# Per-head schedule across the engines: fills moved earlier, key-norm epsilon add moved to ScalarE, weight-split work regrouped on GpSimd

A Trainium2 kernel in raw Bass, reviewed for correctness before it was run.

## The reference

~~~python
import math
import jax, jax.numpy as jnp
from jax import lax
import numpy as np
D_MODEL = 1024
BATCH = 1
SEQ = 2048
DEPTH = 1
CHUNK = 64
RMS_EPS = 1e-6
GDN_HEADS = 8
GDN_DK = 128
GDN_DV = 128
GDN_CONV = 4
SWA_HEADS = 16
SWA_KV_HEADS = 2
SWA_HEAD_DIM = 64
SWA_WINDOW = 128
SWA_BAND_CHUNKS = SWA_WINDOW // CHUNK
REL_BUCKETS = 32
REL_MAX_DIST = 128
GDN_QK_W = GDN_HEADS * GDN_DK
GDN_V_W = GDN_HEADS * GDN_DV
GDN_CONV_CH = 2 * GDN_QK_W + GDN_V_W
SWA_Q_W = SWA_HEADS * SWA_HEAD_DIM
SWA_KV_W = SWA_KV_HEADS * SWA_HEAD_DIM
IN_SPLITS = (GDN_QK_W, GDN_QK_W, GDN_V_W, GDN_HEADS, GDN_HEADS, GDN_V_W,
             SWA_Q_W, SWA_KV_W, SWA_KV_W, SWA_Q_W, D_MODEL, D_MODEL)
D_IN = sum(IN_SPLITS)
SPLIT_POINTS = tuple(int(v) for v in np.cumsum(IN_SPLITS)[:-1])
kernel_name = "hybrid_gdn_swa_sink_gated_merge"
def rms_norm(x, w):
    xf = x.astype(jnp.float32)
    y = xf * lax.rsqrt(jnp.mean(xf * xf, axis=-1, keepdims=True) + RMS_EPS)
    return (y * w.astype(jnp.float32)).astype(x.dtype)
def l2_normalize(x):
    xf = x.astype(jnp.float32)
    return (xf * lax.rsqrt(jnp.sum(xf * xf, axis=-1, keepdims=True) + 1e-6)).astype(x.dtype)
def causal_depthwise_conv(x, w):
    K = w.shape[0]
    T = x.shape[1]
    xp = jnp.pad(x, ((0, 0), (K - 1, 0), (0, 0)))
    return sum(xp[:, k:k + T] * w[k] for k in range(K))
def t5_relative_bucket(rel):
    nb = REL_BUCKETS // 2
    ret = (rel > 0).astype(np.int32) * nb
    n = np.abs(rel)
    max_exact = nb // 2
    large = max_exact + (np.log(np.maximum(n, 1) / max_exact) / math.log(REL_MAX_DIST / max_exact)
                         * (nb - max_exact)).astype(np.int32)
    large = np.minimum(large, nb - 1)
    return (ret + np.where(n < max_exact, n, large)).astype(np.int32)
def banded_relative_bias(rel_table):
    S = SWA_BAND_CHUNKS * CHUNK
    q_pos = np.arange(CHUNK)[:, None]
    k_pos = np.arange(S)[None, :] - (SWA_BAND_CHUNKS - 1) * CHUNK
    buckets = t5_relative_bucket(k_pos - q_pos)
    return jnp.transpose(rel_table[buckets], (2, 0, 1))
def gated_delta_rule(q, k, v, g, beta):
    out_dtype = v.dtype
    B, T, H, dk = q.shape
    dv = v.shape[-1]
    NC = T // CHUNK
    f32 = jnp.float32
    q = q.astype(f32) * (dk ** -0.5)
    k = k.astype(f32)
    v = v.astype(f32)
    def vec_chunks(a):
        return a.reshape(B, NC, CHUNK, H, a.shape[-1]).transpose(1, 0, 3, 2, 4)
    def scal_chunks(a):
        return a.astype(f32).reshape(B, NC, CHUNK, H).transpose(1, 0, 3, 2)
    qc, kc, vc = vec_chunks(q), vec_chunks(k), vec_chunks(v)
    gc = jnp.cumsum(scal_chunks(g), axis=-1)
    bc = scal_chunks(beta)
    lower = np.tril(np.ones((CHUNK, CHUNK), dtype=bool))
    strict = np.tril(np.ones((CHUNK, CHUNK), dtype=bool), -1)
    decay = jnp.exp(jnp.where(lower, gc[..., :, None] - gc[..., None, :], -jnp.inf))
    kb = kc * bc[..., None]
    vb = vc * bc[..., None]
    n_mat = jnp.where(strict, -jnp.einsum('nbhid,nbhjd->nbhij', kb, kc) * decay, 0.0)
    t_mat = jnp.eye(CHUNK, dtype=f32) + n_mat
    p_mat = n_mat
    for _ in range(int(math.log2(CHUNK)) - 1):
        p_mat = jnp.einsum('nbhij,nbhjk->nbhik', p_mat, p_mat)
        t_mat = t_mat + jnp.einsum('nbhij,nbhjk->nbhik', t_mat, p_mat)
    u = jnp.einsum('nbhij,nbhjd->nbhid', t_mat, vb)
    w = jnp.einsum('nbhij,nbhjd->nbhid', t_mat, kb * jnp.exp(gc)[..., None])
    qk = jnp.einsum('nbhid,nbhjd->nbhij', qc, kc) * decay
    qg = qc * jnp.exp(gc)[..., None]
    g_last = gc[..., -1]
    kd = kc * jnp.exp(g_last[..., None] - gc)[..., None]
    def step(state, inp):
        u_i, w_i, qk_i, qg_i, kd_i, gl_i = inp
        v_new = u_i - jnp.einsum('bhcd,bhde->bhce', w_i, state)
        o_i = jnp.einsum('bhcd,bhde->bhce', qg_i, state) + jnp.einsum('bhij,bhje->bhie', qk_i, v_new)
        state = state * jnp.exp(gl_i)[..., None, None] + jnp.einsum('bhcd,bhce->bhde', kd_i, v_new)
        return state, o_i
    s0 = jnp.zeros((B, H, dk, dv), f32)
    _, o = lax.scan(step, s0, (u, w, qk, qg, kd, g_last))
    return o.transpose(1, 0, 3, 2, 4).reshape(B, T, H, dv).astype(out_dtype)
def band_keys(a, n_chunks):
    parts = []
    for j in range(SWA_BAND_CHUNKS - 1, -1, -1):
        parts.append(jnp.pad(a, ((0, 0), (j, 0), (0, 0), (0, 0), (0, 0)))[:, :n_chunks])
    return jnp.concatenate(parts, axis=2)
def swa_sink_attention(q, k, v, sinks, bias):
    B, T, Hq, D = q.shape
    Hkv = k.shape[2]
    G = Hq // Hkv
    NC = T // CHUNK
    S = SWA_BAND_CHUNKS * CHUNK
    qc = q.reshape(B, NC, CHUNK, Hkv, G, D)
    kb = band_keys(k.reshape(B, NC, CHUNK, Hkv, D), NC)
    vb = band_keys(v.reshape(B, NC, CHUNK, Hkv, D), NC)
    logits = jnp.einsum('bnqhgd,bnshd->bnhgqs', qc, kb).astype(jnp.float32) * (D ** -0.5)
    logits = logits + bias.astype(jnp.float32).reshape(Hkv, G, CHUNK, S)
    key_chunk = np.arange(NC)[:, None] - (SWA_BAND_CHUNKS - 1) + np.arange(S)[None, :] // CHUNK
    valid = key_chunk >= 0
    logits = jnp.where(valid[None, :, None, None, None, :], logits, -jnp.inf)
    sink = sinks.astype(jnp.float32).reshape(Hkv, G)[None, None, :, :, None, None]
    m = jnp.maximum(jnp.max(logits, axis=-1, keepdims=True), sink)
    p = jnp.exp(logits - m)
    probs = p / (jnp.sum(p, axis=-1, keepdims=True) + jnp.exp(sink - m))
    o = jnp.einsum('bnhgqs,bnshd->bnqhgd', probs.astype(v.dtype), vb)
    return o.reshape(B, T, Hq, D)
def hybrid_layer(x, norm_w, w_in, conv_w, a_log, dt_bias, gdn_norm_w, attn_sinks,
                 w_o_a, w_o_b, w_out, pos_bias):
    B, T, _ = x.shape
    h = rms_norm(x, norm_w)
    z = h @ w_in
    (qa, ka, va, b_a, a_a, za, qb, kb, vb, zb, gate_a, gate_b) = jnp.split(z, SPLIT_POINTS, axis=-1)
    qkv = jax.nn.silu(causal_depthwise_conv(jnp.concatenate([qa, ka, va], axis=-1), conv_w))
    qa, ka, va = jnp.split(qkv, (GDN_QK_W, 2 * GDN_QK_W), axis=-1)
    qa = l2_normalize(qa.reshape(B, T, GDN_HEADS, GDN_DK))
    ka = l2_normalize(ka.reshape(B, T, GDN_HEADS, GDN_DK))
    va = va.reshape(B, T, GDN_HEADS, GDN_DV)
    beta = jax.nn.sigmoid(b_a.astype(jnp.float32))
    g = -jnp.exp(a_log.astype(jnp.float32)) * jax.nn.softplus(a_a.astype(jnp.float32) + dt_bias.astype(jnp.float32))
    oa = gated_delta_rule(qa, ka, va, g, beta)
    oa = rms_norm(oa, gdn_norm_w) * jax.nn.silu(za.reshape(B, T, GDN_HEADS, GDN_DV))
    ya = oa.reshape(B, T, GDN_V_W) @ w_o_a
    ob = swa_sink_attention(qb.reshape(B, T, SWA_HEADS, SWA_HEAD_DIM),
                            kb.reshape(B, T, SWA_KV_HEADS, SWA_HEAD_DIM),
                            vb.reshape(B, T, SWA_KV_HEADS, SWA_HEAD_DIM),
                            attn_sinks, pos_bias)
    ob = ob.reshape(B, T, SWA_Q_W) * jax.nn.silu(zb)
    yb = ob @ w_o_b
    merged = jax.nn.sigmoid(gate_a) * ya + jax.nn.sigmoid(gate_b) * yb
    return x + merged @ w_out
def setup_inputs(seed: int = 0) -> dict:
    key = jax.random.key(seed)
    ks = jax.random.split(key, 14)
    f32 = jnp.float32
    nrm = jax.random.normal
    x = nrm(ks[0], (BATCH, SEQ, D_MODEL), f32)
    norm_w = 1.0 + 0.02 * nrm(ks[1], (DEPTH, D_MODEL), f32)
    w_in = nrm(ks[2], (DEPTH, D_MODEL, D_IN), f32) * D_MODEL ** -0.5
    conv_w = nrm(ks[3], (DEPTH, GDN_CONV, GDN_CONV_CH), f32) * GDN_CONV ** -0.5
    a_log = jnp.log(jax.random.uniform(ks[4], (DEPTH, GDN_HEADS), f32, minval=1.0, maxval=16.0))
    dt = jnp.exp(jax.random.uniform(ks[5], (DEPTH, GDN_HEADS), f32,
                                    minval=math.log(1e-3), maxval=math.log(1e-1)))
    dt_bias = dt + jnp.log(-jnp.expm1(-dt))
    gdn_norm_w = 1.0 + 0.02 * nrm(ks[6], (DEPTH, GDN_DV), f32)
    attn_sinks = nrm(ks[7], (DEPTH, SWA_HEADS), f32)
    w_o_a = nrm(ks[8], (DEPTH, GDN_V_W, D_MODEL), f32) * GDN_V_W ** -0.5
    w_o_b = nrm(ks[9], (DEPTH, SWA_Q_W, D_MODEL), f32) * SWA_Q_W ** -0.5
    w_out = nrm(ks[10], (DEPTH, D_MODEL, D_MODEL), f32) * D_MODEL ** -0.5
    rel_bias = 0.5 * nrm(ks[11], (REL_BUCKETS, SWA_HEADS), f32)
    final_norm_w = 1.0 + 0.02 * nrm(ks[12], (D_MODEL,), f32)
    return {"x": x, "norm_w": norm_w, "w_in": w_in, "conv_w": conv_w, "a_log": a_log,
            "dt_bias": dt_bias, "gdn_norm_w": gdn_norm_w, "attn_sinks": attn_sinks,
            "w_o_a": w_o_a, "w_o_b": w_o_b, "w_out": w_out, "rel_bias": rel_bias,
            "final_norm_w": final_norm_w}
def reference(x, norm_w, w_in, conv_w, a_log, dt_bias, gdn_norm_w, attn_sinks,
              w_o_a, w_o_b, w_out, rel_bias, final_norm_w):
    pos_bias = banded_relative_bias(rel_bias)
    for layer in range(DEPTH):
        x = hybrid_layer(x, norm_w[layer], w_in[layer], conv_w[layer], a_log[layer], dt_bias[layer],
                         gdn_norm_w[layer], attn_sinks[layer], w_o_a[layer], w_o_b[layer],
                         w_out[layer], pos_bias)
    return rms_norm(x, final_norm_w)
_drawn_inputs = setup_inputs
def setup_inputs(seed=0):
    import zlib
    import numpy as np
    out = dict(_drawn_inputs(seed))
    spreads = {}
    factors = {'norm_w': 4.999, 'gdn_norm_w': 8.0, 'attn_sinks': 8.0, 'final_norm_w': 2.887}
    for name, (base, spread) in spreads.items():
        noise = np.random.default_rng([zlib.crc32(name.encode()), seed]).standard_normal(out[name].shape)
        drawn = base * np.exp(spread * noise) if base else spread * noise
        out[name] = __import__('jax').numpy.asarray(drawn.astype(out[name].dtype))
    for name, factor in factors.items():
        out[name] = (out[name] * factor).astype(out[name].dtype)
    return out
~~~

## The kernel before

This version passed the check below.

Parts that the change does not touch are left out, as marked.

~~~python
from contextlib import ExitStack
import numpy as np
import concourse.bass as bass
from concourse import mybir
P = 128
D = 1024
KT = D // P
SEQ = 2048
TB = 512
NB = SEQ // TB
NT = TB // P
H = 8
CH = 64
NC = TB // CH
DH = 64
CONV = 4
TILE = KT * P
EPS = 1e-6
NEG = -3.0e38
BL = 32
LEVELS = 4
HEAD_TILES = 6
PRO_TILES = 2
GATE_TILES = 2 * KT
OUT_TILES = 8
FILL_GATES = 6
SLOTS = 3
F32 = mybir.dt.float32
F32R = mybir.dt.float32r
ALU = mybir.AluOpType
ACT = mybir.ActivationFunctionType
AX = mybir.AxisListType.X
IDENT, UPTO, AFTER, NEGSTRICT, ONES, HALF_UPTO, HALF_REST, MASKED = range(8)
G, BETA, EGC, EGL, ETAIL = range(5)
def tile_uses():
    uses = [("pro", 0, i) for i in range(PRO_TILES)]
    for b in range(NB):
        uses += [("head", b, i) for i in range(H * HEAD_TILES)]
        uses += [("gate", b, i) for i in range(GATE_TILES)]
        uses += [("ya", b, i) for i in range(KT)]
        uses += [("yb", b, i) for i in range(KT)]
# ... lines 42 to 45 left out
USES = tile_uses()
USE = {use: n for n, use in enumerate(USES)}
WEIGHTS = list(dict.fromkeys((kind, i) for kind, _, i in USES))
WEIGHT = [WEIGHTS.index((kind, i)) for kind, _, i in USES]
TILES = len(WEIGHTS)
FRESH = [WEIGHT.index(f) == n for n, f in enumerate(WEIGHT)]
GEMM = [sum(kind != "out" for kind, _, _ in USES[:n]) for n in range(len(USES))]
# ... lines 53 to 56 left out
def saves(n):
    return sum(FRESH[m] for m in range(n % SLOTS, n + 1, SLOTS))
def loads(n):
    return sum(not FRESH[m] for m in range(n % SLOTS, n + 1, SLOTS))
def read_steps(n1, t):
    return (n1 - 1) * NT + t + 1 - min(n1, H)
# ... lines 63 to 83 left out
def build_program(nc, x, w_tiles, w_ba, norm_w, gdn_norm_w, decay_bias, step_const, bias, final_w, masks, saved, sum_rows, out):
    with ExitStack() as ctx:
        def sb(name, shape, dt=F32):
            return ctx.enter_context(nc.sbuf_tensor(name, shape, dt))
        def sem(name, n=None):
            if n is None:
                return ctx.enter_context(nc.semaphore(name))
            return [ctx.enter_context(nc.semaphore(f"{name}{i}")) for i in range(n)]
# ... lines 92 to 98 left out
        ba_w = sb("ba_w", [P, KT, 4 * H], F32R)
        w_sl = sb("w_sl", [P, SLOTS, 2, TILE], F32R)
        area1 = sb("area1", [P, 7 * TB])
        area2 = sb("area2", [P, 15 * TB])
# ... lines 103 to 134 left out
        sty = sb("sty", [P, 16])
        ssq = sb("ssq", [P, 2, NT])
        ssk = sb("ssk", [P, NT])
        rk = sb("rk", [P, NT])
        qo = sb("qo", [P, 2, NT])
# ... lines 140 to 161 left out
        HALVES = ((0, CH), (CH, P))
        BLOCKS = tuple(slice(r, r + BL) for r in range(0, P, BL))
        CORNERS = ((BLOCKS[0], BLOCKS[1]), (BLOCKS[2], BLOCKS[3]))
# ... lines 165 to 195 left out
        bank = [ctx.enter_context(nc.psum_tensor(f"bank{i}", [P, TB], F32)) for i in range(6)]
        last_banks = ctx.enter_context(nc.psum_tensor("last_banks", [P, 2, TB], F32))
# ... lines 198 to 207 left out
        lo_ready = sem("lo_ready")
        w_saved = sem("w_saved", SLOTS)
        w_in = sem("w_in", SLOTS)
        tile_done = sem("tile_done")
        z_read = sem("z_read", 2)
# ... lines 213 to 252 left out
        qk_done = sem("qk_done")
        ssq_ready = sem("ssq_ready", 2)
        ssk_ready = sem("ssk_ready")
        rk_ready = sem("rk_ready")
        oa_high = sem("oa_high")
# ... lines 258 to 292 left out
        exp_ready = sem("exp_ready", 2)
        prob_ready = sem("prob_ready", 2)
        prt_done = sem("prt_done", 2)
        pts_ready = sem("pts_ready", 2)
# ... lines 297 to 319 left out
        DVE_PRO, DVE_HEAD, DVE_PROJ, ACT_PRO = 11, 20, 10, 3
# ... lines 321 to 325 left out
        def _(sp):
# ... lines 327 to 334 left out
            for n in range(len(USES)):
                s, f = n % SLOTS, WEIGHT[n]
                if FRESH[n]:
                    sp.wait_ge(lo_ready, f + 1)
# ... lines 339 to 341 left out
                else:
                    if FRESH[n - SLOTS]:
                        sp.wait_ge(w_saved[s], 16 * saves(n - SLOTS))
                    first = WEIGHT.index(f)
                    sp.wait_ge(w_saved[first % SLOTS], 16 * saves(first))
                    sp.wait_ge(tile_done, n - SLOTS + 1)
                    sp.dma_start(w_sl[:, s, :, :].rearrange("p a n -> p (a n)").bitcast(F32), saved[f]).then_inc(w_in[s], 16)
            for t in range(NT):
# ... lines 350 to 354 left out
        def _(pool):
            pool.memset(kb[:, :], 0.0).then_inc(zeroed, 1)
            pool.memset(vb[:, :], 0.0).then_inc(zeroed, 1)
            pool.memset(qbd[:, :, :], 0.0).then_inc(zeroed, 1)
            pool.memset(hist[:, :, :, :], 0.0).then_inc(zeroed, 1)
            pool.memset(half[:, :], -0.5).then_inc(zeroed, 1)
            pool.wait_ge(zeroed, 5)
            def low_part(n):
                f, s = WEIGHT[n], n % SLOTS
                pool.wait_ge(hi_ready, f + 1)
                pool.tensor_tensor(w_sl[:, s, 1, :], w_raw[:, f % 2, :], w_sl[:, s, 0, :].bitcast(F32),
                                   ALU.subtract).then_inc(lo_ready, 1)
            fresh = iter([n for n in range(len(USES)) if FRESH[n]])
            def low(count):
                for _ in range(count):
                    for n in [next(fresh, None)]:
                        if n is not None:
                            low_part(n)
            def power(dst, src, n, src_ready, value, ready):
                pool.wait_ge(src_ready, value)
                pool.tensor_tensor(dst, src, half[:, 0:n], ALU.pow).then_inc(ready, 1)
            def decays(h, n1):
                pool.wait_ge(row_moved, row_moves(n1))
                pool.wait_ge(ecums, 2 * ((n1 - 1) // H + 1))
                after(pool, dec_ready, n1 - 1)
                pool.tensor_tensor(exponent[:, :, :].rearrange("p t (a c) -> p t a c", a=2),
                                   sums_row[:, :, :].rearrange("p t (a c) -> p t a c", a=2),
                                   sums_at[:, :, :, h, None].rearrange("p a t o -> p t a o").to_broadcast([P, NT, 2, CH]),
                                   ALU.subtract).then_inc(row_read, 1)
                pool.wait_ge(row_read, n1)
                pool.tensor_tensor(exponent[:, :, :], exponent[:, :, :], mk[:, MASKED:MASKED + 1, :].to_broadcast([P, NT, P]),
                                   ALU.add).then_inc(gup_ready, 1)
            def head(h, n1, last):
                power(rk[:, :], ssk[:, :], NT, ssk_ready, n1, rk_ready)
                low(2)
                if not last:
                    pool.wait_ge(nmx_ready[1], n1)
                    decays(h + 1, n1 + 1)
                low(2)
                power(rqo[:, :, :].rearrange("p a t -> p (a t)"), qo[:, :, :].rearrange("p a t -> p (a t)"), 2 * NT,
                      qo_ready, n1, rqo_ready)
                low(2)
            power(st4[:, 4:8], st4[:, 8:12], NT, x_mean, 1, x_rstd)
            pool.wait_ge(x_diag, 1)
            low(1)
            pool.wait_ge(h_lo, KT)
            low(SLOTS - 1)
            pool.wait_ge(const_in, 16 * 4)
            low(HEAD_TILES - 1)
            for b in range(NB):
                after(pool, y_stored, b * 16)
                decays(0, b * H + 1)
                if b == 0:
                    low(SLOTS)
                for h in range(H):
                    head(h, b * H + h + 1, h == H - 1)
                low(GATE_TILES - FILL_GATES - SLOTS - 1)
                if b + 1 < NB:
                    power(st4[:, 4:8], st4[:, 8:12], NT, x_mean, b + 2, x_rstd)
                if b == 0:
                    low(TILES)
                if b + 1 < NB:
                    power(sty[:, 4:8], sty[:, 8:12], NT, y_mean, b + 1, y_rstd)
                else:
                    for t in range(NT):
                        power(sty[:, 4 + t:5 + t], sty[:, 8 + t:9 + t], 1, row_mean, t + 1, row_rstd)
        @block.scalar
        def _(act):
            def load_x(j, ts=range(NT)):
                for t in ts:
                    act.dma_start(x_sb[:, t, :], x[j][:, t, :]).then_inc(x_landed[t], 16)
            load_x(0, (0, 1))
            act.dma_start(mk[:, :, :], masks).then_inc(const_in, 16)
            act.dma_start(nw[:, :], norm_w).then_inc(const_in, 16)
            act.dma_start(gnw[:, :], gdn_norm_w).then_inc(const_in, 16)
            act.dma_start(db[:, :, :], decay_bias).then_inc(const_in, 16)
            act.dma_start(ba_raw, w_ba).then_inc(ba_in, 16)
            def high_part(n):
                f, s = WEIGHT[n], n % SLOTS
                act.wait_ge(raw_in[f % 2], 16 * (f // 2 + 1))
                if n >= SLOTS and FRESH[n - SLOTS]:
                    act.wait_ge(w_saved[s], 16 * saves(n - SLOTS))
                act.activation(w_sl[:, s, 0, :], w_raw[:, f % 2, :], ACT.Copy).then_inc(hi_ready, 1)
            def product(n):
                act.wait_ge(tile_done, n + 1)
            def rounds(n):
                return n + SLOTS < len(USES) and FRESH[n + SLOTS]
            def refill(n):
                if rounds(n):
                    high_part(n + SLOTS)
            def sums(j, t):
                return j * NT + t + 1 - (1 if j or t == NT - 1 else 0)
# ... lines 447 to 452 left out
            def rstd_rows(j):
                act.wait_ge(bc_done, j + 1)
                act.activation(rstd_x, bank[7][:, :], ACT.Copy).then_inc(bc_ready, 1)
            def h_high(j, k):
                if j:
                    act.wait_ge(tile_done, USE["gate", j - 1, GATE_TILES - 1] + 1)
                act.wait_ge(h32_ready, j * KT + k + 1)
                act.activation(hT_hi[:, k, :], h32[k % 2], ACT.Copy).then_inc(h_hi, 1)
            square_x(0)
            high_part(0)
# ... lines 463 to 472 left out
            def prologue(b):
# ... lines 474 to 476 left out
                act.wait_ge(ba_product, b1)
                act.activation(ba_t, bank[7][:, :], ACT.Copy).then_inc(ba_copied, 1)
                yield
                after(act, ot_done, b * H)
                ch.inc(act.activation(kb[:, 0:CH], kb[:, TB:TB + CH], ACT.Copy))
                ch.link(act.activation(vb[:, 0:CH], vb[:, TB:TB + CH], ACT.Copy))
                product(n)
                act.activation(kb[:, CH:CH + TB], bank[bank_of(n)][:, :], ACT.Copy).then_inc(z_read[bank_of(n)], 1)
                refill(n)
                yield
# ... lines 487 to 489 left out
                product(n + 1)
                act.activation(vb[:, CH:CH + TB], bank[bank_of(n + 1)][:, :], ACT.Copy).then_inc(z_read[bank_of(n + 1)], 1)
                act.wait_ge(sp_in, b1)
                act.activation(pa[:, 1, :, :], pa[:, 4, :, :], ACT.Ln).then_inc(lns, 1)
                refill(n + 1)
                yield
                for v, bk in enumerate((7, 6)):
                    act.wait_ge(vwin_t, b * 2 + v + 1)
                    act.activation(vwin[:, v * NT:(v + 1) * NT, :], bch(bk), ACT.Copy).then_inc(vwin_ready, 1)
                yield
                act.wait_ge(cums, 2 * b + 1)
                act.activation(sc_all[:, EGC:ETAIL + 1, :, :].rearrange("p q t h -> p (q t h)"),
                               bank[7][:, 0:3 * NT * H], ACT.Exp).then_inc(ecums, 1)
                act.activation(sums_at[0:CH, 1, :, :].rearrange("p t h -> p (t h)"), bank[7][0:CH, 3 * NT * H:4 * NT * H], ACT.Copy)
                act.activation(sums_t[:, :], bank[7][0:NT * H, P:2 * P], ACT.Copy).then_inc(rows_ready, 1)
                act.wait_ge(rows_ready, b1)
                act.dma_start(sum_rows, sums_t[:, :]).then_inc(row_moved, 16)
                yield
                act.wait_ge(cums, 2 * b1)
                sums_col = bank[7][:, 2 * P:2 * P + NT * H]
                act.activation(sums_at[:, 0, :, :].rearrange("p t h -> p (t h)"), sums_col, ACT.Copy)
                act.activation(sums_at[CH:P, 1, :, :].rearrange("p t h -> p (t h)"), sums_col[CH:P], ACT.Copy).then_inc(ecums, 1)
                load_row(b, 0)
                assert ch.k == ACT_PRO
# ... lines 514 to 520 left out
            def project(b, h):
# ... lines 522 to 524 left out
                act.dma_start(stc[:, par, :], step_const[h]).then_inc(step_in, 16)
                act.dma_start(bias_sb[:, par, :, :], bias[n1 - 1]).then_inc(step_in, 16)
                if h:
                    load_row(b, h)
# ... lines 529 to 531 left out
                def conv_in(i):
                    bk = bank_of(n + i)
                    product(n + i)
                    act.activation(zraw[:, i, CONV - 1:], bank[bk][:, :], ACT.Copy).then_inc(z_read[bk], 1)
                    refill(n + i)
                def silu_done(k):
# ... lines 538 to 556 left out
                after(act, lg_done[1], n1 - 1)
                act.activation(qbd[0:DH, :, 0:CH], zq[0:DH, 0:NT], ACT.Copy, scale=DH ** -0.5)
                act.activation(qbd[DH:P, :, CH:P], zq[DH:P, 0:NT], ACT.Copy, scale=DH ** -0.5)
                act.activation(qpl[:, :, :], zq[:, NT:NC], ACT.Copy, scale=DH ** -0.5).then_inc(z_read[bk], 1)
                refill(n + 3)
                yield
# ... lines 563 to 575 left out
                    act.activation(gate[j], bank[bank_of(n)][:, :], ACT.Tanh, scale=0.5).then_inc(z_read[bank_of(n)], 1)
                    refill(n)
                    yield
                    if j in (1, 2):
                        yield
            def last_fill(b):
                act.wait_ge(head_dve_done, b * H + H - 1)
                act.wait_ge(ot_done, b * H + H - 1)
                yield from gates(b, range(FILL_GATES))
            def head(par, n1, fill):
                n4, n5 = ((n1 - 1) * i for i in (NT, LEVELS))
                sc = scs[:, par, :, :]
                def squares(dst, src, ready, i, junk):
                    act.wait_ge(tr_done[i], n1)
                    for t in range(NT):
                        ins = act.activation(junk[:, t, :], src[:, t, :], ACT.Square,
                                             accum_out=dst[:, t:t + 1])
                    ins.then_inc(ready, 1)
                def scaled(dst, src, scale, ready):
                    for t in range(NT):
                        ins = act.activation(dst[:, t, :], src[:, t, :], ACT.Copy, scale=scale[:, t:t + 1])
                    ins.then_inc(ready, 1)
                squares(ssq[:, 1, :], bch(3), ssq_ready[1], 1, junk_k)
                act.wait_ge(gup_ready, n1)
                act.activation(dec, exponent[:, :, :], ACT.Exp).then_inc(dec_ready, 1)
                squares(ssq[:, 0, :], bch(2), ssq_ready[0], 0, junk_q)
                act.wait_ge(ssq_ready[1], n1)
                act.wait_ge(ksc_ready, n1)
                scaled(kd, bch(3), ksc, kd_ready)
                act.wait_ge(f_ready, n1)
                for r in BLOCKS:
                    ins = act.activation(f_blk[r], tt[r, :, r], ACT.Copy)
                ins.then_inc(pt0_ready, 1)
                act.wait_ge(tr_done[2], n1)
                scaled(vr, bch(4), kn, vr_ready)
                fill(1)
                sink = stc[:, par, 3 * CONV:3 * CONV + 1]
                def softmax_exp(g):
                    act.wait_ge(nmx_ready[g], n1)
                    for t in range(NT):
                        act.activation(lg[:, t, :], lg[:, t, :], ACT.Exp, bias=nmx[:, t:t + 1],
                                       accum_out=psum_row[:, t:t + 1])
                    act.activation(esink[:, :], nmx[:, :], ACT.Exp, bias=sink).then_inc(exp_ready[g], 1)
                def probs_copy(g):
                    act.wait_ge(prt_done[g], n1)
                    act.activation(pts, bch(4), ACT.Copy).then_inc(pts_ready[g], 1)
                softmax_exp(0)
                probs_copy(0)
                fill(1)
                act.wait_ge(merge_product, merges(n1, 1))
                act.activation(yt, bch(5)[:, :, 0:BL], ACT.Copy).then_inc(merge_act, 1)
                act.wait_ge(merge_product, merges(n1, 3))
                act.activation(t11[:, 0:NT // 2], bch(7)[:, 0:NT // 2, 0:CH], ACT.Copy).then_inc(merge_act, 1)
                fill(1)
                def state(t):
                    if t or n1 > H:
                        act.wait_ge(qs_done, read_steps(n1, t))
                        act.activation(o1_sb[:, t % 2, :], bank[2][:, 0:P], ACT.Copy, scale=sc[:, EGC, t:t + 1]
                                       ).then_inc(o1_ready, 1)
                    act.wait_ge(y_done, n4 + (t + 1))
                    act.activation(y_sb[:, t % 2, :], bank[5][:, 0:P], ACT.Copy).then_inc(y_ready, 1)
                def square_o(t):
                    act.wait_ge(o_ready, n4 + (t + 1))
# ... lines 639 to 670 left out
            for b in range(NB):
# ... lines 672 to 679 left out
                if more:
                    act.wait_ge(ot_done, b1 * H)
                    load_x(b1)
                for j in range(FILL_GATES, GATE_TILES):
                    for _ in gates(b, (j,)):
                        pass
                    if more and j == FILL_GATES + 2:
                        square_x(b1)
                if more:
# ... lines 689 to 700 left out
                for c in range(KT):
# ... lines 702 to 705 left out
                    act.wait_ge(merged_ready, b * KT + c + 1)
                    act.activation(oa_hi[:, c, :], gate[2 * c], ACT.Copy, scale=0.5).then_inc(m_hi, 1)
                pro = prologue(b1) if more else iter(())
                next(pro, None)
# ... lines 710 to 718 left out
                if not more:
                    def scale_half(t):
                        act.wait_ge(row_rstd, t + 1)
                        act.activation(y_out[:, t, 0:TB], y_out[:, t, 0:TB], ACT.Copy, scale=sty[:, 4 + t:5 + t]).then_inc(row_half, 1)
                    for t in range(NT):
                        act.wait_ge(half_added, t + 1)
# ... lines 725 to 748 left out
        def _(dve):
# ... lines 750 to 752 left out
            def norm_x(j):
                dve.wait_ge(x_ssq, (j + 1) * NT - 1)
                dve.tensor_scalar(st4[:, 8:12], st4[:, 0:4], 1.0 / D, EPS, ALU.mult, ALU.add).then_inc(x_mean, 1)
                dve.wait_ge(x_rstd, j + 1)
                dve.tensor_tensor(diag_x, mk[:, IDENT:IDENT + 1, :].to_broadcast([P, NT, P]),
# ... lines 758 to 859 left out
                for i, dst in ((3, za), (4, zb)):
                    slot = bank_of(n + i + 1)
                    yield from silu(i, bank[slot][:, :], dst[:, par, :], z_read[slot])
                assert ch.k == DVE_PROJ, ch.k
            def output_split(b, hh):
                n1, zat = b * H + hh + 1, za[:, hh % 2, :]
                dve.wait_ge(ot_read, n1)
                oah = oa_hi[:, hh, :]
                dve.tensor_scalar(oah, zat, 1.0, None, ALU.mult).then_inc(oa_high, 1)
                dve.wait_ge(oa_high, n1)
                dve.tensor_tensor(oa_lo[:, hh, :], zat, oah.bitcast(F32), ALU.subtract
                                  ).then_inc(head_dve_done, 1)
            def head(b, hh, fill):
                par, n1 = hh % 2, b * H + hh + 1
                n4, n6 = ((n1 - 1) * i for i in (NT, LEVELS + 1))
                ch = Chain(dve, dve_head, (n1 - 1) * DVE_HEAD)
                za_n, zb_n = USE["head", b, hh * HEAD_TILES + 4], USE["head", b, hh * HEAD_TILES + 5]
                sc = scs[:, par, :, :]
                if b:
                    dve.wait_ge(s_kept, n1 - H)
                    copy(s_cur[:, 0, :], s_all[:, hh, :]).then_inc(s0_ready, 1)
                dve.wait_ge(sc_ready, n1)
                dve.tensor_scalar(negc[:, :], sc[:, EGC, :], -1.0, None, ALU.mult)
                dve.wait_ge(ssq_ready[1], n1)
                dve.tensor_scalar(ssk[:, :], ssq[:, 1, :], 4 * EPS, None, ALU.add).then_inc(ssk_ready, 1)
                dve.wait_ge(dec_ready, n1)
                ch.inc(dve.tensor_tensor(dec_n, dec, mk[:, NEGSTRICT:NEGSTRICT + 1, :].to_broadcast([P, NT, P]), ALU.mult))
                dve.wait_ge(rk_ready, n1)
                dve.wait_ge(ssk_ready, n1)
                ch.inc(dve.scalar_tensor_tensor(kn[:, :], rk[:, :], 0.5, ssk[:, :], ALU.mult, ALU.mult))
                ch.link(dve.tensor_tensor(rk2[:, :], rk[:, :], rk[:, :], ALU.mult))
                ch.link(dve.tensor_tensor(bj[:, :], rk2[:, :], sc[:, BETA, :], ALU.mult))
                dve.tensor_tensor(ksc[:, :], bj[:, :], sc[:, ETAIL, :], ALU.mult).then_inc(ksc_ready, 1)
                dve.wait_ge(kk_done, n1)
                for t in range(NT):
                    ins = dve.scalar_tensor_tensor(tt[:, t, :], bch(6)[:, t, :], bj[:, t:t + 1], dec_n[:, t, :],
                                                   ALU.mult, ALU.mult)
                ins.then_inc(f_ready, 1)
                if hh:
                    output_split(b, hh - 1)
                def first_powers():
                    dve.wait_ge(pt0_ready, n1)
                    dve.transpose(p_blk, f_blk)
                    dve.tensor_tensor(u_blk, f_blk, stacked[:, None, :].to_broadcast([P, NT, BL]), ALU.add).then_inc(powers_ready, 1)
                def turned_corner():
                    for a in BLOCKS[0:2]:
                        for c in BLOCKS[2:4]:
                            ins = dve.transpose(od[c, :, a], tt[a, :, c])
                    ins.then_inc(od_ready, 1)
                def attention():
# ... lines 910 to 913 left out
                    ins.then_inc(attn_ready, 1)
                    dve.wait_ge(ssq_ready[0], n1)
                    ch.link(dve.tensor_scalar(qo[:, 0, :], ssq[:, 0, :], 4 * EPS, None, ALU.add))
                    ch.inc(dve.reciprocal(iq2[:, :], qo[:, 0, :]))
                def level(l):
# ... lines 919 to 944 left out
                def logits(g):
                    dve.wait_ge(lg_done[g], n1)
                    if g:
                        dve.wait_ge(prt_done[0], n1)
                        ch.inc(dve.tensor_tensor(lg, bch(3), bias_sb[:, par, 1:2, :].to_broadcast([P, NT, P]), ALU.add))
                    else:
                        dve.wait_ge(f_ready, n1)
                        ch.inc(dve.tensor_tensor(lg[:, 0, :], bank[3][:, 0:P], bias_sb[:, par, 0, :], ALU.add))
                        ch.inc(dve.tensor_tensor(lg[:, 1:NT, :], bch(3)[:, 1:NT, :],
                                                 bias_sb[:, par, 1:2, :].to_broadcast([P, NT - 1, P]), ALU.add))
                    ch.sync()
                    ch.link(dve.tensor_reduce(mx[:, :], lg, AX, ALU.max))
                    dve.tensor_scalar(nmx[:, :], mx[:, :], sink, -1.0, ALU.max, ALU.mult).then_inc(nmx_ready[g], 1)
                def quotient(g):
                    dve.wait_ge(exp_ready[g], n1)
                    ch.link(dve.tensor_tensor(den[:, :], psum_row[:, :], esink[:, :], ALU.add))
                    ch.link(dve.reciprocal(rden[:, :], den[:, :]))
                    dve.tensor_tensor(lg, lg, rden[:, :, None].to_broadcast([P, NT, P]), ALU.mult).then_inc(prob_ready[g], 1)
                def gated(g):
                    dve.wait_ge(z_read[bank_of(zb_n)], reads_before(zb_n) + 1)
                    dve.wait_ge(pv_done[g], n1)
                    part = slice(g * NT * CH, (g + 1) * NT * CH)
                    dve.tensor_tensor(zb[:, par, part], bank[3 if g else 4][:, 0:NT * CH], zb[:, par, part], ALU.mult).then_inc(pv_read[g], 1)
                logits(0)
                first_powers()
                attention()
                turned_corner()
                fill(1)
                quotient(0)
                fill(1)
                level(1)
                fill(1)
                for l in range(2, LEVELS + 1):
                    level(l)
                diagonal()
                inner_corners()
                dve.wait_ge(merge_product, merges(n1, 3))
                copy(z_sb[:, 0:NT // 2], bch(5)[:, 0:NT // 2, 0:CH]).then_inc(merge_dve, 1)
                gated(0)
                corner()
                fill(1)
                logits(1)
                dve.wait_ge(vr_ready, n1)
                for t in range(NT):
                    if b or t:
                        dve.wait_ge(ks_done, read_steps(n1, t))
                        dve.scalar_tensor_tensor(r_sb[:, :], bank[5][:, 0:P], negc[:, t:t + 1], vr[:, t, :], ALU.mult, ALU.add
                                                 ).then_inc(r_ready, 1)
                    if t != 2:
                        fill(1)
                    if t:
                        dve.wait_ge(s_ready, state_steps(n1, t - 1))
                    elif b:
# ... lines 998 to 1024 left out
                ch.link(dve.tensor_tensor(qo[:, 1, :], sso[:, :], iq2[:, :], ALU.mult))
                dve.tensor_scalar(qo[:, 1, :], qo[:, 1, :], 1.0 / (P * P), EPS, ALU.mult, ALU.add).then_inc(qo_ready, 1)
                gated(1)
                dve.wait_ge(pv_read[1], n1)
# ... lines 1029 to 1048 left out
            for b in range(NB):
# ... lines 1050 to 1091 left out
                if not more:
# ... lines 1093 to 1095 left out
                    def mean(t):
                        dve.wait_ge(row_ssq, NT + t + 1)
                        dve.scalar_tensor_tensor(sty[:, 8 + t:9 + t], sty[:, t:t + 1], EPS, sty[:, 12 + t:13 + t], ALU.add, ALU.add).then_inc(row_mean, 1)
                    def final(t):
                        dve.wait_ge(row_rstd, t + 1)
# ... lines 1101 to 1135 left out
                dve.wait_ge(y_ssq, b1 * NT)
                dve.tensor_scalar(sty[:, 8:12], sty[:, 0:4], 1.0 / D, EPS, ALU.mult, ALU.add).then_inc(y_mean, 1)
                dve.wait_ge(y_rstd, b1)
                for t in range(NT):
# ... lines 1140 to 1144 left out
        def _(pe):
# ... lines 1146 to 1149 left out
            def weights(n):
                if FRESH[n]:
                    pe.wait_ge(lo_ready, WEIGHT[n] + 1)
                else:
                    pe.wait_ge(w_in[n % SLOTS], 16 * loads(n))
            def gemm_steps(n, v_hi, v_lo):
                s, bk = n % SLOTS, bank_of(n)
                weights(n)
                after(pe, z_read[bk], reads_before(n))
# ... lines 1159 to 1213 left out
            def project(b, h):
                for k in range(HEAD_TILES):
                    yield from gemm_steps(USE["head", b, h * HEAD_TILES + k], hT_hi, hT_lo)
            def gates(b):
                for j in range(FILL_GATES):
                    yield from gemm_steps(USE["gate", b, j], hT_hi, hT_lo)
            def head(b, par, n1, fill):
                n4, n5 = ((n1 - 1) * i for i in (NT, LEVELS))
                q, k, vv = (qkv[:, par, i, :] for i in range(3))
                def transposes(i, src):
                    pe.wait_ge(silu_ready[i], n1)
                    for t in range(NT):
                        ins = pe.transpose(bch(2 + i)[:, t, :], src[:, t * P:(t + 1) * P], ident)
                    ins.then_inc(tr_done[i], 1)
                transposes(1, k)
                transposes(0, q)
                for dst, src, done in ((bch(6), k, kk_done), (bch(7), q, qk_done)):
                    for t in range(NT):
                        c = slice(t * P, (t + 1) * P)
                        ins = pe.matmul(dst[:, t, :], k[:, c], src[:, c], start=True, stop=True)
                    ins.then_inc(done, 1)
                after(pe, ot_read, n1 - 1)
                transposes(2, vv)
                fill(7)
                def apply(l):
                    c0, c1 = (0 if l <= LEVELS else BL), (2 * BL if l > 1 else BL)
                    pe.wait_ge(powers_ready, powers(n1, l))
                    for t in range(NT):
                        for r in BLOCKS:
                            ins = pe.matmul(bch(6)[r, t, c0:c1], p_blk[r, t, :], fu_blk[r, t, c0:c1], start=True, stop=True)
                    ins.then_inc(powers_done, 1)
                def inner_in():
                    pe.wait_ge(merge_dve, merges(n1, 1))
                    pe.wait_ge(dec_ready, n1)
                    for t in range(NT):
                        for a, c in CORNERS:
                            ins = pe.matmul(bch(5)[c, t, 0:BL], tt[a, t, c], vt[a, t, :], start=True, stop=True)
                    ins.then_inc(merge_product, 1)
                def inner_out():
                    pe.wait_ge(merge_act, merge_copies(n1, 1))
                    pe.wait_ge(attn_ready, n1)
                    for t in range(NT):
                        for a, c in CORNERS:
                            ins = pe.matmul(bch(7)[a, t, 0:BL], yt[c, t, :], u_blk[c, t, :], start=True, stop=True)
                    ins.then_inc(merge_product, 1)
                def merge_in():
                    pe.wait_ge(diag_ready, n1)
# ... lines 1261 to 1277 left out
                        ins = pe.matmul(bch(3)[:, t, :], qbd[:, t, :], kb[:, t * CH:t * CH + P], start=True, stop=True)
                    ins.then_inc(lg_done[0], 1)
                def logits_quarters():
                    pe.wait_ge(prob_ready[0], n1)
                    for t in range(NT):
                        c = (NT + t) * CH
                        for lo, hi in HALVES:
                            ins = pe.matmul(bch(3)[lo:hi, t, :], qpl[lo:hi, t, :], kb[lo:hi, c:c + P], start=True, stop=True)
                    ins.then_inc(lg_done[1], 1)
                def probs(g):
                    pe.wait_ge(prob_ready[g], n1)
                    pe.wait_ge(vr_ready if g == 0 else pv_read[0], n1)
                    for t in range(NT):
                        ins = pe.transpose(bch(4)[:, t, :], lg[:, t, :], ident)
                    ins.then_inc(prt_done[g], 1)
                def values(g):
                    pe.wait_ge(vwin_ready, (b + 1) * 2)
                    pe.wait_ge(pts_ready[g], n1)
                    for t in range(NT):
                        for lo, hi in ((0, CH), (CH, P)):
                            ins = pe.matmul(pv(bank[3 if g else 4])[lo:hi, t, :], vwin[:, g * NT + t, lo:hi], pts[:, t, lo:hi], start=True, stop=True)
                    ins.then_inc(pv_done[g], 1)
                logits_padded()
                fill(8)
                for l in range(1, LEVELS + 2):
                    apply(l)
                    fill(1)
                    if l == 1:
                        probs(0)
                inner_in()
                fill(1)
                inner_out()
                logits_quarters()
                merge_in()
                values(0)
                merge_out()
                fill(2)
                for t in range(NT):
                    c = slice(t * P, (t + 1) * P)
                    if b or t:
                        if t:
                            pe.wait_ge(s_ready, state_steps(n1, t - 1))
                        else:
                            pe.wait_ge(s0_ready, n1 - H)
                        pe.matmul(bank[5][:, 0:P], k[:, c], s_cur[:, t % 2, :], start=True, stop=True).then_inc(ks_done, 1)
                        if t:
                            after(pe, o1_ready, read_steps(n1, t - 1))
                        else:
                            pe.wait_ge(ssq_ready[0], n1)
                        pe.matmul(bank[2][:, 0:P], q[:, c], s_cur[:, t % 2, :], start=True, stop=True).then_inc(qs_done, 1)
                    fill(2 if t % 2 else 3)
# ... lines 1329 to 1385 left out
            for b in range(NB):
# ... lines 1387 to 1390 left out
                for h in range(H):
# ... lines 1392 to 1395 left out
                    head(b, h % 2, b * H + h + 1, fill)
                for j in range(FILL_GATES, GATE_TILES):
                    gemm(USE["gate", b, j], hT_hi, hT_lo)
                    if more and j == GATE_TILES - 2:
                        pe.wait_ge(ot_read, (b + 1) * H)
                        for k in range(5):
# ... lines 1402 to 1419 left out
                for half_n in range(2):
                    for q in range(NT):
                        n = USE["out", b, half_n * NT + q]
                        s = n % SLOTS
                        weights(n)
                        if half_n == 0:
# ... lines 1426 to 1455 left out
OUT_BANKS = ((2, 3, 4, 5), (6, 7, 2, 3))
# ... lines 1457 to 1463 left out
def kernel(x, norm_w, w_in, conv_w, a_log, dt_bias, gdn_norm_w, attn_sinks, w_o_a, w_o_b, w_out, rel_bias, final_norm_w):
# ... lines 1465 to 1496 left out
    full = full.reshape(2, H, CH, P).transpose(1, 0, 2, 3).reshape(H, P, P)
    bias = np.empty((NB, H, P, 2, P), f32)
    bias[:, :, :, 0] = full
    bias[:, :, :, 1] = full
    bias[0, :, :, 0, 0:CH] = NEG
    bias = bias.reshape(NB * H, P, 2, P)
    i = np.arange(P)
    s, j = i[:, None], i[None, :]
# ... lines 1505 to 1507 left out
    ins = {
# ... lines 1509 to 1514 left out
        "step_const": step_const,
        "bias": bias,
        "final_w": np.broadcast_to(final_norm_w[None], (P, D)),
        "masks": masks,
# ... lines 1519 to 1521 left out
    for name, a in ins.items():
        a = np.ascontiguousarray(a)
        arrays[f"in_{name}"] = a
        args.append(nc.dram_tensor(f"in_{name}", a.shape, mybir.dt.from_np(a.dtype), kind="ExternalInput").ap())
    out = nc.dram_tensor("out_y", (NB, P, NT, D), F32, kind="ExternalOutput").ap()
    saved = nc.dram_tensor("saved_w", (TILES, P, 2 * TILE), F32, kind="Internal").ap()
    sum_rows = nc.dram_tensor("sum_rows", (NT * H, P), F32, kind="Internal").ap()
# ... lines 1529 to 1533 left out
~~~

## The change

The change shortens the critical path of each head. The small `ssk` add moves from VectorE to ScalarE, next to the squares it reads, so that the power on GpSimd starts sooner. One projection fill on ScalarE and two on VectorE move forward into waiting time, and `turned_corner()` goes ahead of the first logits. TensorE finishes a whole projection tile before `logits_padded()`, and GpSimd holds its low-part subtractions until the first softmax quotient is done, with the counts shifted to keep the same totals.

~~~diff
--- before.py
+++ after.py
@@ -385,13 +385,14 @@
                 pool.tensor_tensor(exponent[:, :, :], exponent[:, :, :], mk[:, MASKED:MASKED + 1, :].to_broadcast([P, NT, P]),
                                    ALU.add).then_inc(gup_ready, 1)
             def head(h, n1, last):
                 power(rk[:, :], ssk[:, :], NT, ssk_ready, n1, rk_ready)
-                low(2)
+                pool.wait_ge(prob_ready[0], n1)
+                low(3)
                 if not last:
                     pool.wait_ge(nmx_ready[1], n1)
                     decays(h + 1, n1 + 1)
-                low(2)
+                low(1)
                 power(rqo[:, :, :].rearrange("p a t -> p (a t)"), qo[:, :, :].rearrange("p a t -> p (a t)"), 2 * NT,
                       qo_ready, n1, rqo_ready)
                 low(2)
             power(st4[:, 4:8], st4[:, 8:12], NT, x_mean, 1, x_rstd)
@@ -404,12 +405,12 @@
             for b in range(NB):
                 after(pool, y_stored, b * 16)
                 decays(0, b * H + 1)
                 if b == 0:
-                    low(SLOTS)
+                    low(SLOTS - 1)
                 for h in range(H):
                     head(h, b * H + h + 1, h == H - 1)
-                low(GATE_TILES - FILL_GATES - SLOTS - 1)
+                low(GATE_TILES - FILL_GATES - SLOTS)
                 if b + 1 < NB:
                     power(st4[:, 4:8], st4[:, 8:12], NT, x_mean, b + 2, x_rstd)
                 if b == 0:
                     low(TILES)
@@ -595,21 +596,22 @@
                     for t in range(NT):
                         ins = act.activation(dst[:, t, :], src[:, t, :], ACT.Copy, scale=scale[:, t:t + 1])
                     ins.then_inc(ready, 1)
                 squares(ssq[:, 1, :], bch(3), ssq_ready[1], 1, junk_k)
+                act.wait_ge(ssq_ready[1], n1)
+                act.activation(ssk[:, :], ssq[:, 1, :], ACT.Copy, bias=4 * EPS).then_inc(ssk_ready, 1)
                 act.wait_ge(gup_ready, n1)
                 act.activation(dec, exponent[:, :, :], ACT.Exp).then_inc(dec_ready, 1)
                 squares(ssq[:, 0, :], bch(2), ssq_ready[0], 0, junk_q)
-                act.wait_ge(ssq_ready[1], n1)
                 act.wait_ge(ksc_ready, n1)
                 scaled(kd, bch(3), ksc, kd_ready)
                 act.wait_ge(f_ready, n1)
                 for r in BLOCKS:
                     ins = act.activation(f_blk[r], tt[r, :, r], ACT.Copy)
                 ins.then_inc(pt0_ready, 1)
+                fill(1)
                 act.wait_ge(tr_done[2], n1)
                 scaled(vr, bch(4), kn, vr_ready)
-                fill(1)
                 sink = stc[:, par, 3 * CONV:3 * CONV + 1]
                 def softmax_exp(g):
                     act.wait_ge(nmx_ready[g], n1)
                     for t in range(NT):
@@ -879,10 +881,8 @@
                     dve.wait_ge(s_kept, n1 - H)
                     copy(s_cur[:, 0, :], s_all[:, hh, :]).then_inc(s0_ready, 1)
                 dve.wait_ge(sc_ready, n1)
                 dve.tensor_scalar(negc[:, :], sc[:, EGC, :], -1.0, None, ALU.mult)
-                dve.wait_ge(ssq_ready[1], n1)
-                dve.tensor_scalar(ssk[:, :], ssq[:, 1, :], 4 * EPS, None, ALU.add).then_inc(ssk_ready, 1)
                 dve.wait_ge(dec_ready, n1)
                 ch.inc(dve.tensor_tensor(dec_n, dec, mk[:, NEGSTRICT:NEGSTRICT + 1, :].to_broadcast([P, NT, P]), ALU.mult))
                 dve.wait_ge(rk_ready, n1)
                 dve.wait_ge(ssk_ready, n1)
@@ -964,15 +964,15 @@
                     dve.wait_ge(z_read[bank_of(zb_n)], reads_before(zb_n) + 1)
                     dve.wait_ge(pv_done[g], n1)
                     part = slice(g * NT * CH, (g + 1) * NT * CH)
                     dve.tensor_tensor(zb[:, par, part], bank[3 if g else 4][:, 0:NT * CH], zb[:, par, part], ALU.mult).then_inc(pv_read[g], 1)
+                turned_corner()
+                fill(1)
                 logits(0)
                 first_powers()
                 attention()
-                turned_corner()
                 fill(1)
                 quotient(0)
-                fill(1)
                 level(1)
                 fill(1)
                 for l in range(2, LEVELS + 1):
                     level(l)
@@ -1233,9 +1233,9 @@
                         ins = pe.matmul(dst[:, t, :], k[:, c], src[:, c], start=True, stop=True)
                     ins.then_inc(done, 1)
                 after(pe, ot_read, n1 - 1)
                 transposes(2, vv)
-                fill(7)
+                fill(8)
                 def apply(l):
                     c0, c1 = (0 if l <= LEVELS else BL), (2 * BL if l > 1 else BL)
                     pe.wait_ge(powers_ready, powers(n1, l))
                     for t in range(NT):
@@ -1297,9 +1297,9 @@
                         for lo, hi in ((0, CH), (CH, P)):
                             ins = pe.matmul(pv(bank[3 if g else 4])[lo:hi, t, :], vwin[:, g * NT + t, lo:hi], pts[:, t, lo:hi], start=True, stop=True)
                     ins.then_inc(pv_done[g], 1)
                 logits_padded()
-                fill(8)
+                fill(7)
                 for l in range(1, LEVELS + 2):
                     apply(l)
                     fill(1)
                     if l == 1:
~~~

## The check

The check is the build for the chip, then a run in the instruction-level simulator with its race detector on. The run must end, and the outputs must be finite and agree with the reference within bounds. The ways it can end:

A. it passes
B. a data race: two accesses to the same memory (SBUF, PSUM or DRAM) that nothing orders, a PSUM bank conflict among them
C. a semaphore race: a wait that different increments can meet, or an increment or clear that is not ordered with a wait and can change what the wait sees
D. deadlock or hang: instructions wait on each other for ever, whether the build finds the cycle, the simulator stops, or the run times out
E. NaN or inf turns up in an output or on the way
F. wrong values: finite, but they differ from the reference by more than the check allows
G. a read of memory that was never written or still holds another tile's data, or an access out of bounds
H. the build refuses the kernel: no space, an operand or instruction that the hardware rules do not allow, or a check of the builder such as low-precision accumulation
I. the chip stops the program with an error

## The review, before the run

**`tt`, the moved `turned_corner()` (least trust).** VectorE writes `tt` with four `scalar_tensor_tensor` instructions, and only the last carries `ins.then_inc(f_ready, 1)`. `turned_corner()` then reads it on the same engine with `dve.transpose(od[c, :, a], tt[a, :, c])`, and it has no wait of its own.

Before the change, `logits(0)` ran first and contains `dve.wait_ge(f_ready, n1)`. `first_powers()` also waited on `pt0_ready`, which ScalarE raises after `f_ready`. Both waits now come after the transposes.

The only code left between write and read is `if hh: output_split(b, hh - 1)`.
- For `hh >= 1`, its `dve.wait_ge(oa_high, n1)` waits on a later VectorE instruction, which covers the writes by in-order completion.
- For `hh == 0` nothing remains, and that includes the very first head (`b = 0`).

Program order on VectorE is not enough: the Trainium skill's page "VectorE: DVE Perf Modes" reports stale same-engine read-after-write without a semaphore. The kernel itself treats such pairs as hazards:
- `oa_high` is raised and awaited on VectorE.
- `ch.link` separates `rk2`, `bj` and `ksc`.
- `ch.sync()` stands before the max.
- GpSimd waits on its own `row_read`.

The race detector should report `tt` in the first head.

**`ssk` moved to ScalarE: safe.** Its input has the self-wait `act.wait_ge(ssq_ready[1], n1)`. Its readers, the GpSimd power and `kn`, wait on `ssk_ready`, still one increment per head from one engine. The next head's overwrite is ordered: power, `rk_ready`, `kn`, chain, `ksc_ready`, and ScalarE waits on `ksc_ready` before leaving the head. The moved `ssq_ready[1]` wait still precedes the `kd` writes. The value is still the sum plus `4 * EPS`.

**GpSimd counts: safe.**
- Lows before the loop are 1 + 2 + 5 = 8, covering uses 0 to 7. `low(SLOTS - 1)` makes 10, so uses 8 and 9 are ready.
- TensorE takes 8 + 7 + 1 = 16 fill steps before `probs(0)`. If a tile is eight steps, that is two tiles, uses 8 and 9, so the new `prob_ready[0]` wait starves nothing.
- `low(3)` then covers 10 to 12, whose high parts come from `refill(7)`, `refill(8)` and `refill(9)`. None of these needs GpSimd beyond what it has done before the low that waits for it.
- Each head still does 3 + 1 + 2 = 6. After eight heads the total is 58, and `16 - 6 - 3 = 7` gives 65. The old path gave 59 + 6 = 65.

**Fill order and deadlock: partly open.** ScalarE's first fill now precedes `vr`. TensorE first needs `vr_ready` at `probs(0)`, after the first tile is complete, so that is safe. VectorE's first fill needs at most ScalarE's first fill and tile one, which `fill(8)` finishes before `logits_padded()`.

VectorE's second fill now stands before `quotient(0)`. ScalarE's second fill stands after `probs_copy(0)`, which needs `prob_ready[0]` from that quotient. If VectorE's second step needs ScalarE's second step, this is a cycle. The project bodies are left out, so it cannot be closed. The `tt` hazard comes earlier in time anyway.

**Last head of a block: safe.** `last_fill` waits on `head_dve_done` up to `b * H + H - 1`. `output_split` raises that before `turned_corner()`.

**`od` reuse.** VectorE has passed `kk_done` for this head, and TensorE issues that after the previous head's reads. Aliases of `od` in the shared areas are not visible and are a smaller second risk.

**Numerics, shapes, build.** No shape changes. `ACT.Copy` with a float bias is an ordinary immediate. The chain totals `DVE_HEAD` and `DVE_PROJ` do not move, because the removed `ssk` add was not in a chain.

Chances: A 0.15, B 0.62, C 0.02, D 0.16, E 0.01, F 0.02, G 0.01, H 0.01, I 0.00

Forecast: B.

## The result

The version failed with a data race.

~~~text
RaceCondition: Single-core race (core 0)
READ(area2) without proper synchronization with prior op WRITE(area2) which is DVE instruction #67, but this READ is only synchronized with DVE instructions through #65.
Prior Instruction I-6244 : DVE TensorScalarPtr wait:S[kk_done]>=1 out=[dt.float32@area2_set+4096:[[7680, 128], [1, 128]]] in=[dt.float32@last_banks_set:[[1024, 128], [1, 128]], dt.float32@bj_set:[[4, 128], [1, 1]], dt.float32@area2_set+1536:[[7680, 128], [1, 128]]] op0=AluOpType.mult reverse0=False op1=AluOpType.mult reverse1=False apply_transpose=False is_tensor_scalar_addr=False is_scalar_tensor_tensor=True is_tensor_tensor_scan=False negate_second_output=False 
Current Instruction I-6248 : DVE StreamTranspose out=[dt.float32@area2_set+494592:[[7680, 32], [64, 4], [1, 32]]] in=[dt.float32@area2_set+4160:[[7680, 32], [128, 4], [1, 32]]] 
~~~

## The repair

A later version passed the same check. Against the failing version:

~~~diff
--- before.py
+++ after.py
@@ -959,18 +959,19 @@
                     dve.wait_ge(exp_ready[g], n1)
                     ch.link(dve.tensor_tensor(den[:, :], psum_row[:, :], esink[:, :], ALU.add))
                     ch.link(dve.reciprocal(rden[:, :], den[:, :]))
                     dve.tensor_tensor(lg, lg, rden[:, :, None].to_broadcast([P, NT, P]), ALU.mult).then_inc(prob_ready[g], 1)
                 def gated(g):
                     dve.wait_ge(z_read[bank_of(zb_n)], reads_before(zb_n) + 1)
                     dve.wait_ge(pv_done[g], n1)
                     part = slice(g * NT * CH, (g + 1) * NT * CH)
                     dve.tensor_tensor(zb[:, par, part], bank[3 if g else 4][:, 0:NT * CH], zb[:, par, part], ALU.mult).then_inc(pv_read[g], 1)
+                dve.wait_ge(f_ready, n1)
                 turned_corner()
                 fill(1)
                 logits(0)
                 first_powers()
                 attention()
                 fill(1)
                 quotient(0)
                 level(1)
                 fill(1)
~~~

## Why

**The lines.** In the VectorE `head`, four `dve.scalar_tensor_tensor(tt[:, t, :], ...)` instructions write `tt`. Only the last raises a semaphore: `ins.then_inc(f_ready, 1)`. The change put `turned_corner()` ahead of `logits(0)`. Its instructions, `dve.transpose(od[c, :, a], tt[a, :, c])`, read `tt` on the same engine and contain no wait.

**What ordered them before.** `logits(0)` contains `dve.wait_ge(f_ready, n1)`. `first_powers()` contains `dve.wait_ge(pt0_ready, n1)`, and ScalarE raises `pt0_ready` only after its own `act.wait_ge(f_ready, n1)`. Both calls stood before `turned_corner()`, so both waits came ahead of the transposes. After the move both come behind them.

**Reading the message.**
- The row pitch of `area2` in the message is 7680 elements, which is 15 * 512. The write at offset 4096 therefore starts at partition 0, column 4096. It covers 128 partitions and 128 columns and carries the wait `kk_done >= 1`. That is the `t = 0` write of head `n1 = 1`.
- The read starts at 4160, which is 64 columns further. It takes 32 partitions, four tiles at step 128, and 32 columns. That is `tt[BLOCKS[0], :, BLOCKS[2]]`.
- Its output offset 494592 equals 64 * 7680 + 3072, so it starts at partition 64, which is `BLOCKS[2]`. This is the first of the four transposes.
- I-6244 to I-6247 fit the four writes and I-6248 the first transpose, with nothing between. In this head `hh` is 0, so `if hh: output_split(b, hh - 1)` emits nothing.

The write is DVE instruction #67. The reader is known to be ordered only through #65. Counting back, #66 fits the `ksc` product and #65 the `bj` product, which is in a `ch.link`. That fits a self-wait attached by the chain, but the body of `Chain` is left out, so this is an inference. The message names only the first write. The same read also spans the tiles of the other three, and nothing waits for those either.

**Which heads.** For `hh >= 1`, `output_split` contains `dve.wait_ge(oa_high, n1)`. It waits on a VectorE instruction issued after the `tt` writes, and so it covers them. The gap is open only where `hh` is 0, once per block (`n1` = 1, 9, 17, 25). The run stopped at the first; the others are not run.

**The repair.** One line is added: `dve.wait_ge(f_ready, n1)` before `turned_corner()`. The last `tt` write raises `f_ready`. With VectorE finishing in order, reaching `n1` shows that all four writes are done. This is a cure, because it puts a real completion wait between writer and reader. It cannot hang, since the increment comes earlier on the same engine. The wait inside `logits(0)` remains and is now redundant.

**What has nothing to do with it.** The repaired version keeps all the rest of the change and passes. That includes the `ssk` add on ScalarE, the new `prob_ready[0]` wait and the `low` counts on GpSimd, `fill(8)` and `fill(7)` on TensorE, and the moved fills on ScalarE and VectorE. None of these races or deadlocks in the check. Writing `od` earlier passes too.

**What is not settled.** Whether any value was stale in the failing run is not shown. The detector stopped at the missing order, before any output was compared.

## On a chip

Harm is possible in principle but looks unlikely here, and nothing was run on a chip. The Trainium skill's page "VectorE: DVE Perf Modes" measures stale same-engine reads without a semaphore, but also says that in the measured cases one intervening VectorE instruction removes them; if that holds for these instructions, it leaves only the `t = 3` tile exposed to the first transpose. The same page's model holds back an instruction whose output starts in another quadrant than the last output, and the first transpose writes from partition 64 after writes from partition 0, so by that model it would start only after `tt` is finished; the page calls this a model without vendor documentation.

## The review in hindsight

The review named the letter, the buffer, the moved call and the head. The deciding step was to ask what still stood between the `tt` writes and the transposes once `logits(0)` and `first_powers()` had moved behind them. It then split the answer by `hh`: `output_split` supplies a wait through `oa_high` only for `hh >= 1`, so "For `hh == 0` nothing remains, and that includes the very first head". The tool's message confirms it exactly, with `kk_done >= 1` on the writer.

The fill order that it left partly open, VectorE's second fill before `quotient(0)`, is unchanged in the repaired version, which passes. So there is no cycle there. The project bodies needed to close it by reading are left out.

One small limit concerns the hardware argument. It cited stale same-engine reads in general, but not that the same page reports the stale reads gone, in the cases it measured, with one instruction between the pair, and describes instructions held by quadrant. This does not touch the forecast, which rested on the detector and on the kernel's own habit of self-waits.

## What to carry to other kernels

When a call moves earlier within one engine's program, list the waits it used to inherit from the calls ahead of it, and check that each one it relied on still stands before it. Program order on VectorE does not count as ordering for a write followed by a read; a completion wait or an explicit drain is needed. Check the first trip and every conditional trip separately, since a wait inside an `if` can cover all heads but the one that skips it.
